# A change to a kernel

A Trainium2 kernel in raw Bass. Each change is traced through the code before it is run; then its result is given, and at the end why.

## The inputs

From the reference program:

~~~python
D_MODEL = 1024
BATCH = 1
SEQ = 1024
DEPTH = 1
GRID_W = 64
WIN_R = 8
WIN_C = 16
NA_HEADS = 8
NA_HEAD_DIM = D_MODEL // 16
NA_WIDTH = NA_HEADS * NA_HEAD_DIM
GLA_HEADS = 4
GLA_DK = D_MODEL // 16
GLA_DV = D_MODEL // 8
GLA_KEY_WIDTH = GLA_HEADS * GLA_DK
GLA_VAL_WIDTH = GLA_HEADS * GLA_DV
GLA_RANK = 16
GLA_TAU = 16.0
HGRN_HEADS = 4
HGRN_DK = 128
HGRN_DV = D_MODEL // 8
HGRN_KEY_WIDTH = HGRN_HEADS * HGRN_DK
HGRN_VAL_WIDTH = HGRN_HEADS * HGRN_DV
CHUNK = 16
N_BRANCHES = 3
PROJ_SIZES = (NA_WIDTH, NA_WIDTH, NA_WIDTH,
              GLA_KEY_WIDTH, GLA_KEY_WIDTH, GLA_VAL_WIDTH, GLA_VAL_WIDTH, 2 * GLA_RANK,
              HGRN_KEY_WIDTH, 2 * HGRN_KEY_WIDTH, HGRN_VAL_WIDTH, HGRN_VAL_WIDTH,
              N_BRANCHES * D_MODEL)
PROJ_WIDTH = sum(PROJ_SIZES)
FFN_HIDDEN = ((8 * D_MODEL // 3 + 255) // 256) * 256
N_MOD = 6
RMS_EPS = 1e-6
NEG_INF = -1e30
F_FLOOR = 1e-30
kernel_name = 'hybrid_na_gla_hgrn2_encoder'
_drawn_inputs = setup_inputs
def setup_inputs(seed: int = 0) -> dict:
    key = jax.random.key(seed)
    ks = jax.random.split(key, 24)
    nrm = lambda k, shape, scale: jax.random.normal(k, shape, jnp.float32) * scale
    return {
        'x': nrm(ks[0], (BATCH, SEQ, D_MODEL), 1.0),
        'c': nrm(ks[1], (BATCH, D_MODEL), 1.0),
        'w_ada': nrm(ks[2], (DEPTH, D_MODEL, N_MOD * D_MODEL), D_MODEL ** -0.5),
        'b_ada': nrm(ks[3], (DEPTH, N_MOD * D_MODEL), 0.02),
        'norm1_w': 1.0 + nrm(ks[4], (DEPTH, D_MODEL), 0.02),
        'w_in': nrm(ks[5], (DEPTH, D_MODEL, PROJ_WIDTH), D_MODEL ** -0.5),
        'na_rpb': nrm(ks[6], (DEPTH, NA_HEADS, 2 * WIN_R - 1, 2 * WIN_C - 1), 0.1),
        'gla_lr_up': nrm(ks[7], (DEPTH, 2, GLA_RANK, GLA_KEY_WIDTH), GLA_RANK ** -0.5),
        'gla_lr_bias': nrm(ks[8], (DEPTH, 2, GLA_KEY_WIDTH), 0.02),
        'gla_norm_w': 1.0 + nrm(ks[9], (DEPTH, GLA_DV), 0.02),
        'hgrn_lb_logits': nrm(ks[10], (DEPTH, 2 * HGRN_KEY_WIDTH), 1.0),
        'hgrn_norm_w': 1.0 + nrm(ks[11], (DEPTH, HGRN_DV), 0.02),
        'w_proj_na': nrm(ks[12], (DEPTH, NA_WIDTH, D_MODEL), NA_WIDTH ** -0.5),
        'w_proj_gla': nrm(ks[13], (DEPTH, GLA_VAL_WIDTH, D_MODEL), GLA_VAL_WIDTH ** -0.5),
        'w_proj_hgrn': nrm(ks[14], (DEPTH, HGRN_VAL_WIDTH, D_MODEL), HGRN_VAL_WIDTH ** -0.5),
        'w_out': nrm(ks[15], (DEPTH, D_MODEL, D_MODEL), D_MODEL ** -0.5),
        'norm2_w': 1.0 + nrm(ks[16], (DEPTH, D_MODEL), 0.02),
        'w_ffn_gate': nrm(ks[17], (DEPTH, D_MODEL, FFN_HIDDEN), D_MODEL ** -0.5),
        'w_ffn_up': nrm(ks[18], (DEPTH, D_MODEL, FFN_HIDDEN), D_MODEL ** -0.5),
        'w_ffn_down': nrm(ks[19], (DEPTH, FFN_HIDDEN, D_MODEL), FFN_HIDDEN ** -0.5),
        'final_norm_w': 1.0 + nrm(ks[20], (D_MODEL,), 0.02),
    }
def setup_inputs(seed=0):
    import zlib
    import numpy as np
    out = dict(_drawn_inputs(seed))
    spreads = {}
    factors = {'norm1_w': 4.489,
     'na_rpb': 79.175,
     'gla_lr_bias': 22.076,
     'gla_norm_w': 25.45,
     'hgrn_norm_w': 26.31,
     'norm2_w': 17.354,
     'final_norm_w': 24.605}
    for name, (base, spread) in spreads.items():
        noise = np.random.default_rng([zlib.crc32(name.encode()), seed]).standard_normal(out[name].shape)
        drawn = base * np.exp(spread * noise) if base else spread * noise
        out[name] = __import__('jax').numpy.asarray(drawn.astype(out[name].dtype))
    for name, factor in factors.items():
        out[name] = (out[name] * factor).astype(out[name].dtype)
    return out
~~~

## The kernel

This version passes the check below. Parts that the changes do not touch are left out, as marked.

~~~python
import concourse.bass as bass
from concourse import mybir
from contextlib import ExitStack
F32 = mybir.dt.float32
F32R = mybir.dt.float32r
U8 = mybir.dt.uint8
ACT = mybir.ActivationFunctionType
ALU = mybir.AluOpType
P = 128
D_MODEL = 1024
T = 1024
KD = 8
HALF = 512
NC = 8
LEVELS = [64, 32, 16, 8, 4, 2, 1]
NQ = 2 * len(LEVELS)
NADA = 16
EPS = 1e-6
F_FLOOR = 1e-30
LN_SPLIT = 2.0 ** -50
KF = 11
# ... lines 22 to 40 stand in the diff
    "diff_ready": (0, dict(hgrn_in=2, hgrn=NQ + 2, hgrn_last=NQ, gla=2 + NQ)),
    "exp_ready": (0, dict(hgrn=2 + NQ, gla=2 + NQ)),
    "ksum_ready": (0, dict(hgrn=1)),
    "kdec_ready": (0, dict(hgrn=2, gla=2)),
# ... lines 45 to 51 left out
    "acc_ready": (0, dict(out=2, dn1=2)),
    "sum_done": (0, dict(n2=1, fin=1)),
    "rstd_ready": (0, dict(pre=1, n2=1, fin=1)),
    "norm_ready": (0, dict(pre=8, n2=8, fin=8)),
# ... lines 56 to 78 stand in the diff
    "y_st1": (0, dict(out=1, dn0=1)),
    "out_st": (0, dict(fin=8)),
}
# ... lines 82 to 87 stand in the diff
    for name, (first, per) in PLAN.items():
        n, base[name] = first, {}
        for st in TRIPS:
            base[name][st] = n
            n += TRIPS[st] * per.get(st, 0)
    ctx = ExitStack()
    with ctx:
        sems = {k: ctx.enter_context(nc.semaphore(k)) for k in PLAN if k != "tile"}
        sem = lambda name: ctx.enter_context(nc.semaphore(name))
# ... lines 97 to 108 left out
        pool_step, dve_step = sem("pool_step"), sem("dve_step")
        lr_ld = sem("lr_ld")
        cmask_ld = sem("cmask_ld")
        class Pass:
            def __init__(self, e, stage, i=0):
                self.e, self.st, self.i, self.n = e, stage, i, {}
            def at(self, name, n):
                return base[name][self.st] + PLAN[name][1].get(self.st, 0) * self.i + n
            def up(self, name):
                self.n[name] = self.n.get(name, 0) + 1
                return sems[name]
            def wait(self, name, n):
                v = self.at(name, n)
                if isinstance(v, int) and v <= 0:
                    return
                self.e.wait_ge(sems[name], v)
            def wait_dma(self, name, n):
                v = self.at(name, n) * 16
                if isinstance(v, int) and v <= 0:
                    return
                self.e.wait_ge(sems[name], v)
            def tile(self, j):
                return self.at("tile", j)
            def tile_half(self, j):
                b, k = base["tile"][self.st], TILES[self.st]
                return b // 2 + (k // 2) * self.i + j // 2
            def wait_evac(self, j):
                self.e.wait_ge(tile_free[j % 2], self.tile_half(j) + 1)
            def wait_tile(self, j):
                self.e.wait_ge(tile_done, self.tile(j) + 1)
            def free_tile(self, ins, j):
                ins.then_inc(tile_free[j % 2], 1)
                self.wait_evac(j)
            def own(self, ins, name):
                ins.then_inc(self.up(name), 1)
                self.e.wait_ge(sems[name], self.at(name, self.n[name]))
            def free(self, ins, name, use):
                ins.then_inc(sems[name], 1)
                self.e.wait_ge(sems[name], self.at(name, use + 1))
            def end(self):
                for k, v in self.n.items():
                    TALLY[(k, self.st)] = v
# ... lines 151 to 154 left out
        def at(name, offset, shape, dt=F32):
# ... lines 156 to 162 left out
        WR = sb("WR", [P, 2, 2, KF, P], F32R)
        RAW = sb("RAW", [P, 2, KF, P])
        hs_at = place[0]
        HS = sb("HS", [P, 16, T], F32R)
# ... lines 167 to 169 left out
        BIG = at("BIG", z_at, [P, 24, T], F32R)
        px_at = z_at + 22 * T * 4
        PX = at("PX", px_at, [P, 2, NC, P + 1])
        CB = at("CB", px_at + 2 * NC * (P + 1) * 4, [P, T])
        LR = at("LR", px_at + (2 * NC * (P + 1) + T) * 4, [32, T])
        sb("rest_of_LR", [P, 16])
        PRM = sb("PRM", [P, NPRM])
        MOD = sb("MOD", [P, 48])
        SCL = sb("SCL", [P, 2, KD])
        MT = sb("MT", [P, 8])
# ... lines 180 to 182 left out
        CM = sb("CM", [P, 2, P])
        LUP = sb("LUP", [32, 2, P])
        AN = sb("AN", [P, 2, NC])
        SM = sb("SM", [P, 16])
        MASKF = at("MASKF", hs_at + 10 * T * 4, [P, len(LEVELS), P])
        ONES, IDENT = CM[:, 0, :], CM[:, 1, :]
        zt = lambda k: ZT[:, k, :]
        PD = [ctx.enter_context(nc.psum_tensor(f"PD{j}", [P, T], F32)) for j in range(2)]
        PG = ctx.enter_context(nc.psum_tensor("PG", [P, T], F32))
        PM = ctx.enter_context(nc.psum_tensor("PM", [P, T], F32))
        gates_dr = nc.dram_tensor("gates_scratch", [24, P, T], F32).ap()
        o_dr = nc.dram_tensor("o_scratch", [12, P, T], F32).ap()
        y_dr = nc.dram_tensor("y_scratch", [8, P, T], F32).ap()
        lr_dr = nc.dram_tensor("lr_scratch", [32, T], F32).ap()
        bias_dr = nc.dram_tensor("bias_scratch", [8, P, 14 * 64], F32).ap()
        Q, K0, K1, F0, F1, V, G = range(7)
        XB = [7, 8, 9, 10]
        A0, VT0, KT0, KT1, QD0, QD1, S0, S1, GB = 11, 12, 13, 14, 15, 16, 17, 18, 19
        LNX = KT1
        QRAW = KT0
        gV = [K1, V]
        gG = [G, 19]
# ... lines 205 to 208 left out
        def px_view(d, s):
            lo = 1 - d
            nb = P // (2 * s)
            v = PX[:, d, :, lo:lo + P].rearrange("p c (b t) -> p c b t", t=2 * s)
            r = PX[:, d, :, s:s + 2 * s * (nb - 1) + 1:2 * s] if nb > 1 else PX[:, d, :, s:s + 1]
            r = r.rearrange("p c (b o) -> p c b o", o=1).to_broadcast([P, NC, nb, 2 * s])
# ... lines 215 to 221 stand in the diff
        NTI = at("NTI", z_at + 9216 * 4, [P, 2, 5 * P])
        NCM = at("NCM", z_at + 10496 * 4, [P, 64 + 5 * P])
        def na_step(k):
            t = k % 8
            us = range(0, 4) if t < 2 else range(4, 8) if t > 5 else range(t - 2, t + 3)
            return k // 8, t, list(us)
# ... lines 228 to 230 left out
        def _(sp):
            sp.dma_start(PRM[:, :], prm).then_inc(const_ld, 16)
            sp.dma_start(CM[:, :, :], cmat).then_inc(const_ld, 16)
            sp.dma_start(MASKF[:, :, :], masks).then_inc(const_ld, 16)
            sp.dma_start(CB[:, :], cvec.to_broadcast([P, T])).then_inc(const_ld, 16)
            for k in range(4):
                sp.dma_start(ZT[:, 4 * k:4 * k + 4, :], w_ada[:, 4 * k:4 * k + 4, :]).then_inc(ada_pre[k], 16)
                if k == 0:
                    sp.dma_start(ZT[:, 16:24, :], xt).then_inc(x_ld, 16)
                    sp.dma_start(RAW[:, 1, 0:KD, :], w_lr).then_inc(w_raw[1], 16)
            def load(c, j, src):
# ... lines 242 to 259 stand in the diff
                    c = Pass(sp, st, i)
                    for j in range(per):
                        load(c, j, src[bass.ds(i * per + j, 1)])
        @block.gpsimd
        def _(pool):
            pool.sem_inc(w_raw[0], 16)
# ... lines 266 to 270 left out
            def split(slot, kt, n, half, inc):
                pool.wait_ge(w_raw[slot], 16 * (half + 1))
                if not (isinstance(n, int) and n - 1 <= 0):
                    pool.wait_ge(tile_done, n - 1)
                pool.sem_inc(pool_step, 1)
                raw, hi, lo = RAW[:, slot, 0:kt, :], WR[:, slot, 0, 0:kt, :], WR[:, slot, 1, 0:kt, :]
                pool.tensor_copy(hi, raw).then_inc(w_hi, inc)
# ... lines 278 to 284 stand in the diff
                    for j in range(2):
                        split(j, kt, i * 2 + (b + j), i + b // 2, 1)
        @block.tensor
        def _(pe):
            def dense(c, j, kt, mov, lo_at, each=None):
                pe.wait_ge(w_ready, c.tile(j) + 1)
                pe.wait_ge(tile_free[j % 2], c.tile_half(j))
                s = j % 2
                for k in range(kt):
                    if each is not None:
                        Pass(pe, each[0]).wait("lo_ready", each[1] + k + 1)
                    for n, (w, x) in enumerate(((0, 0), (0, lo_at), (1, 0))):
                        for h in range(2):
                            last = pe.matmul(PD[s][:, h * HALF:(h + 1) * HALF], WR[:, s, w, k, :],
                                             mov[:, k + x, h * HALF:(h + 1) * HALF],
                                             start=(k == 0 and n == 0), stop=(k == kt - 1 and n == 2))
                last.then_inc(tile_done, 1)
            def sum_squares(c, src):
                for ct in range(KD):
                    c.wait("sq_ready", ct + 1)
                    for h in range(2):
                        last = pe.matmul(PG[:, h * HALF:(h + 1) * HALF], ONES, src(ct)[:, h * HALF:(h + 1) * HALF],
                                         start=(ct == 0), stop=(ct == KD - 1))
                    last.then_inc(c.up("sq_used"), 1)
            def total(c, acc):
                for h in range(2):
                    last = pe.matmul(PG[:, h * HALF:(h + 1) * HALF], ONES, acc[:, h * HALF:(h + 1) * HALF],
                                     start=True, stop=True)
                last.then_inc(c.up("sum_done"), 1)
# ... lines 314 to 317 left out
            for k in range(KD):
                c.wait("lo_ready", k + 1)
                for n, (w, x) in enumerate(((0, 0), (0, KD), (1, 0))):
                    for h in range(2):
                        last = pe.matmul(PD[1][:, h * HALF:(h + 1) * HALF], WR[:, 1, w, k, :],
# ... lines 323 to 326 left out
            def turn(c, src, use):
                c.wait("misc_free", use)
                for n in range(NC):
                    last = pe.transpose(PM[:, n * P:(n + 1) * P], src[:, n * P:(n + 1) * P], IDENT)
                last.then_inc(c.up("misc_done"), 1)
# ... lines 332 to 350 left out
            def states(c, use, d, heads):
                c.wait("misc_free", use)
                KT = zt(KT0 + d)
# ... lines 354 to 358 left out
            def outputs(c, use, rows, vt, a):
                c.wait("misc_free", use)
                for n in range(NC):
# ... lines 362 to 367 left out
                    for m, (l, r) in enumerate(terms):
                        last = pe.matmul(PM[:, cols], l, r, start=(m == 0), stop=(m == len(terms) - 1))
                last.then_inc(c.up("misc_done"), 1)
            def head_sums(c, use, nth, sq):
                c.wait("osq_ready", nth + 1)
                for h in range(2):
                    c.wait(f"gram_free{h}", use)
                    pe.matmul(PG[:, h * HALF:(h + 1) * HALF], ONES, zt(sq)[:, h * HALF:(h + 1) * HALF],
                              start=True, stop=True).then_inc(c.up("gram_done"), 1)
# ... lines 377 to 381 left out
            def hgrn_head(c):
# ... lines 383 to 389 left out
                c.wait("misc_free", 3)
# ... lines 391 to 400 left out
                outputs(c, 5, ALL, VT0, A0)
                head_sums(c, 8, 0, A0)
                c.end()
            with pe.Fori(0, TRIPS["hgrn"]) as i:
# ... lines 405 to 412 stand in the diff
                    c.wait("misc_free", d)
                    for h in range(2):
# ... lines 415 to 426 stand in the diff
                c.wait("misc_free", 6)
                for d in range(2):
                    states(c, 6 + d, d, list(zip(ROWS, gVT)))
                    gram(c, d, zt(K0), zt(Q), ROWS[d])
                for l in range(len(LEVELS)):
# ... lines 432 to 483 stand in the diff
                for j in range(6):
                    dense(c, j, 4, BIG[:, 8 * (j % 3):8 * (j % 3) + 8, :], 4, ("mid", 4 * (j % 3)))
            with pe.Fori(0, TRIPS["out"]) as i:
                c = Pass(pe, "out", i)
# ... lines 488 to 507 left out
        def _(act):
            act.sem_inc(sems["gram_free0"], 1)
            act.sem_inc(sems["gram_free1"], 1)
            act.sem_inc(sems["misc_free"], 1)
            act.sem_inc(sems["mod_ready"], 1)
            for m in range(3):
                act.sem_inc(sems[f"gate_st{m}"], 16)
            act.sem_inc(sems["o_st"], 16)
            act.sem_inc(tile_free[0], 1)
# ... lines 517 to 534 left out
            for ct in range(KD):
                c.wait("norm_ready", ct + 1)
                c.own(A(HS[:, ct, :], zt(16 + ct), ACT.Identity, bias=MOD[:, ct:ct + 1], scale=SCL[:, 0, ct:ct + 1]), "hi_ready")
            act.wait_ge(tile_done, 2)
            c.own(A(zt(0)[0:32, :], PD[1][0:32, :], ACT.Copy), "act_own")
            act.sem_inc(tile_free[1], 1)
# ... lines 541 to 547 stand in the diff
            def decays(c, d):
                c.wait("diff_ready", EARLY[c.st] + d + 1)
                x, lo = zt(XB[d]), 1 - d
                dst = zt(QD0) if d == 0 else zt(F1)
# ... lines 552 to 554 left out
            def level_exp(c, q):
                s = LEVELS[q // 2]
                c.wait("diff_ready", EARLY[c.st] + 2 + q + 1)
# ... lines 558 to 560 left out
            def store_gate(c, j, m, row, gb):
                c.wait_tile(j)
                c.wait_dma(f"gate_st{m}", c.n.get(f"gate_st{m}", 0))
                c.free_tile(A(zt(gb), PD[j % 2][:, :], ACT.Sigmoid), j)
                act.dma_start(gates_dr[bass.ds(row, 1)].rearrange("n p t -> (n p) t"), zt(gb)
                              ).then_inc(c.up(f"gate_st{m}"), 16)
            def head_out(c, use, nth, ob, sq, rb, gu):
                c.wait("misc_done", use + 1)
# ... lines 569 to 572 left out
                act.sem_inc(sems["gram_free0"], 1)
                act.sem_inc(sems["gram_free1"], 1)
                c.own(A(zt(rb), zt(rb), ACT.Exp, scale=-0.5), "orstd_ready")
            def store_o(c, nth, row, ob):
                c.wait("o_ready", nth + 1)
                act.dma_start(o_dr[bass.ds(row, 1)].rearrange("n p t -> (n p) t"), zt(ob)).then_inc(c.up("o_st"), 16)
            def raw_tile(c, j, dst):
                c.wait_tile(j)
                c.free_tile(A(zt(dst), PD[j % 2][:, :], ACT.Copy), j)
# ... lines 582 to 603 left out
            def decay_tile(c, j, d):
# ... lines 605 to 607 left out
                act.sem_inc(c.up("f_ready"), 1)
# ... lines 609 to 612 left out
            def fill_head(c, j):
                if j < 4:
                    store_gate(c, j, j - 1, c.i * 3 + (j - 1), GB + j - 1)
                elif j < 6:
                    if j == 5:
                        decay_ln(c, 0)
                    c.wait_dma(f"gate_st{j - 4}", 1)
# ... lines 620 to 629 left out
            raw_tile(c, 3, V)
            c.end()
            with act.Fori(0, TRIPS["hgrn"]) as i:
                hgrn_head(Pass(act, "hgrn", i), i, fill_head)
# ... lines 634 to 652 stand in the diff
                    c.own(A(x, x, ACT.Exp, scale=-1.0), "act_own")
# ... lines 654 to 666 stand in the diff
                for hh in range(2):
                    for h in range(2):
                        c.wait("gram_done", 2 * hh + h + 1)
                        c.free(A(zt(gA[hh])[:, h * HALF:(h + 1) * HALF], PG[:, h * HALF:(h + 1) * HALF], ACT.Copy, scale=2.0),
# ... lines 671 to 719 stand in the diff
            for n in range(12):
                if n % 4 == 0:
                    act.wait_ge(o_ld[n // 4], 16)
                c.own(A(BIG[:, 8 * (n // 4) + n % 4, :], H2[:, n, :], ACT.Copy), "hi_ready")
            c.end()
            with act.Fori(0, TRIPS["merge"]) as i:
                c = Pass(act, "merge", i)
                for j in range(6):
                    act.wait_ge(tile_free[j % 2], c.tile_half(j))
                    act.dma_start(zt(24 + j % 2), gates_dr[bass.ds(i * 6 + j, 1)].rearrange("n p t -> (n p) t")
                                  ).then_inc(c.up(f"in_ld{j % 2}"), 16)
# ... lines 731 to 736 left out
            with act.Fori(0, TRIPS["out"]) as i:
                c = Pass(act, "out", i)
                for j in range(2):
                    act.wait_ge(tile_free[j], c.tile_half(j))
                    act.dma_start(zt(24 + j), xt[:, bass.ds(i * 2 + j, 1), :].rearrange("p n t -> p (n t)")
                                  ).then_inc(c.up(f"in_ld{j}"), 16)
                for j in range(2):
                    x1 = ZT[:, bass.ds(i * 2 + (16 + j), 1), :].rearrange("p n t -> p (n t)")
                    c.wait_evac(j)
                    act.dma_start(y_dr[bass.ds(i * 2 + j, 1)].rearrange("n p t -> (n p) t"), x1
                                  ).then_inc(c.up(f"y_st{j}"), 16)
# ... lines 748 to 801 left out
        def _(dve):
# ... lines 803 to 875 left out
            def carry(c, use, d):
                c.wait("misc_done", use + 1)
                S = chunked(zt(S0 + d))
                ps = chunked(PM[:, :])
                order = list(range(0, 7)) if d == 0 else list(range(7, 0, -1))
                for m, n in enumerate(order):
                    to = S[:, n + 1 if d == 0 else n - 1, :]
                    if m == 0:
                        ins = dve.tensor_copy(to, ps[:, n, :])
                    else:
                        ins = stt(to, S[:, n, :], AN[:, d, n:n + 1], ps[:, n, :], ALU.mult, ALU.add)
                    if m == len(order) - 1:
                        c.free(ins, "misc_free", use)
                    else:
                        c.own(ins, "dve_own")
# ... lines 891 to 907 left out
            def hgrn_head(c, i, last):
# ... lines 909 to 918 left out
                for q in range(NQ):
                    level_products(c, q, K0, K1)
                    if q == 0:
                        carry(c, 4, 1)
                        c.wait("gram_free0", 1)
                        c.wait("gram_free1", 1)
# ... lines 925 to 951 left out
            cumulate(c, 0)
            cumulate(c, 1)
            c.end()
# ... lines 955 to 962 stand in the diff
                    f, x = zt(F0 + d), zt(XB[d])
                    c.own(stt(x, f, -1.0, f, ALU.mult, ALU.max), "ln_in")
                for d in range(2):
                    c.wait("ln_out", d + 1)
                    f = zt(F0 + d)
# ... lines 968 to 987 stand in the diff
                        if q >= 2:
                            c.wait("gram_done", 4 * (q // 2 + 1))
# ... lines 990 to 1037 stand in the diff
                at = 8 * (n // 4) + n % 4
                c.wait("hi_ready", n + 1)
                c.own(tt(BIG[:, at + 4, :], H2[:, n, :], BIG[:, at, :].bitcast(F32), ALU.subtract), "lo_ready")
            c.end()
# ... lines 1042 to 1112 left out
def kernel(**inputs):
# ... lines 1114 to 1125 left out
    w_ada = a["w_ada"][0].T.reshape(48, P, D_MODEL).transpose(1, 0, 2)
    w = a["w_in"][0]
    w_lr = np.concatenate([w[:, 3072:3104], np.zeros((D_MODEL, P - 32), w.dtype)], axis=1)
    w_lr = pieces(w_lr)[0]
    order = []
    gate = [5664 + (2 - g % 3) * D_MODEL + (g // 3) * P for g in range(24)]
    head = [[3616 + P * h, 4128 + P * h, 3104 + P * h, 4640 + P * h] for h in range(4)]
# ... lines 1133 to 1143 stand in the diff
    w_out = pieces(a["w_out"][0])
    wg, wu, wd = pieces(a["w_ffn_gate"][0]), pieces(a["w_ffn_up"][0]), pieces(a["w_ffn_down"][0])
    w_up = np.stack([wg, wu], axis=1).reshape(2, 2 * KF, P, KD, P)
    w_dn = np.stack([wd[:, :, 0:KF], wd[:, :, KF:2 * KF]])
    lup = np.zeros((2, 32, 2, P), w.dtype)
# ... lines 1149 to 1180 left out
~~~

## The check

Each version is built for the chip and then run in the instruction-level simulator with its race detector on. The run must end, and the outputs must be finite and agree with the reference within bounds. A version can fail by a data race, a semaphore race, a deadlock, NaN or inf, wrong values, a read of memory that it has not written, or a refusal by the build. The simulator fills memory that was never written with NaN and refuses most reads of bytes that still belong to an earlier tile. The race detector takes semaphore waits and drains, with what follows from them, as order. Queue order serves between TensorE's matmuls and transposes, except in the row-tile case below; on another engine it does not order a compute instruction's write after an earlier compute instruction's read, whatever the distance. It also counts as data races, when nothing orders them, two engines on one PSUM bank and 32-partition quadrant, reads included; two matmuls from different row tiles of one tiling mode into one bank and quadrant; and two Pool instructions in which different Q7 cores both read or both write the same 16 partitions, the cores being counted from each operand's start partition. A wait on an engine's compute instruction covers its earlier compute instructions. Most reads of SBUF or PSUM bytes last written under another tensor's name are refused, padding included.

## Change 1, to the kernel above

~~~diff
--- before.py
+++ after.py
@@ -22,19 +22,20 @@
 NEG_INF = -1e30
 PC_C, PC_BADA, PC_N1, PC_N2, PC_NF, PC_GN, PC_HN, PC_LB, PC_ZB = 0, 8, 56, 64, 72, 80, 81, 82, 90
 NPRM = 94
-TRIPS = dict(pre=1, hgrn_in=1, hgrn=3, hgrn_last=1, gla=2, na=4, mid=1, merge=4, mid2=1, out=4, n2=1, up0=11, dn0=4, up1=11, dn1=4, fin=1)
-TILES = dict(pre=2, hgrn_in=4, hgrn=8, hgrn_last=8, gla=8, na=4, merge=6, out=2, up0=2, dn0=2, up1=2, dn1=2)
+TRIPS = dict(pre=1, hgrn_in=1, hgrn=3, hgrn_last=1, gla0=1, gla1=1, na=2, mid=1, merge=4, mid2=1, out=4, n2=1, up0=11, dn0=4, up1=11, dn1=4, fin=1)
+TILES = dict(pre=2, hgrn_in=4, hgrn=8, hgrn_last=8, gla0=10, gla1=10, na=6, merge=6, out=2, up0=2, dn0=2, up1=2, dn1=2)
 PLAN = {
     "tile": (0, TILES),
     "gram_done": (0, dict(hgrn=18, gla=36)),
-    "gram_free0": (1, dict(hgrn=9, gla=18, na=1)),
+    "gram_free0": (1, dict(hgrn=9, gla=18, na=2)),
     "gram_free1": (1, dict(hgrn=9, gla=18)),
-    "misc_done": (0, dict(hgrn=6, gla=10, na=1)),
-    "misc_free": (1, dict(hgrn=6, gla=10, na=1)),
-    "dve_own": (0, dict(pre=37, hgrn_in=26, hgrn=56, hgrn_last=30, gla=50, na=27, merge=2, mid2=1, n2=10)),
+    "misc_done": (0, dict(hgrn=6, gla=10, na=2)),
+    "misc_free": (1, dict(hgrn=6, gla=10, na=2)),
+    "dve_own": (0, dict(pre=37, hgrn_in=26, hgrn=56, hgrn_last=30, gla=50, na=54, merge=2, mid2=1, n2=10)),
     "act_own": (0, dict(pre=4, hgrn_in=4, hgrn=23, hgrn_last=19, gla=22, n2=1, fin=1)),
     "param_ready": (0, dict(pre=1)),
     "sig_ready": (0, dict(hgrn=2, gla=2)),
+    "qk_ready": (0, dict(gla1=2)),
     "f_ready": (0, dict(hgrn_in=2, hgrn=2, hgrn_last=0)),
     "ln_in": (0, dict(hgrn_in=2, hgrn=2, hgrn_last=0, gla=2)),
     "ln_out": (0, dict(hgrn_in=2, hgrn=2, hgrn_last=0, gla=2)),
@@ -56,23 +57,23 @@
     "hi_ready": (0, dict(pre=8, mid=12, mid2=8, n2=8, up0=1, up1=1)),
     "lo_ready": (0, dict(pre=8, mid=12, mid2=8, n2=8, up0=1, up1=1)),
     "merged": (0, dict(merge=2)),
-    "s_done": (0, dict(na=16)),
-    "s_read": (0, dict(na=16)),
-    "pv_done": (0, dict(na=1)),
-    "max_ready": (0, dict(na=16)),
-    "p_exp": (0, dict(na=16)),
-    "p_norm": (0, dict(na=16)),
-    "pt_done": (0, dict(na=16)),
-    "pt_ready": (0, dict(na=16)),
-    "ada_ld0": (0, dict(na=1)),
-    "ada_ld1": (0, dict(na=1)),
-    "mod_ready": (1, dict(na=1)),
+    "s_done": (0, dict(na=32)),
+    "s_read": (0, dict(na=32)),
+    "pv_done": (0, dict(na=2)),
+    "max_ready": (0, dict(na=32)),
+    "p_exp": (0, dict(na=32)),
+    "p_norm": (0, dict(na=32)),
+    "pt_done": (0, dict(na=32)),
+    "pt_ready": (0, dict(na=32)),
+    "ada_ld0": (0, dict(na=2)),
+    "ada_ld1": (0, dict(na=2)),
+    "mod_ready": (1, dict(na=2)),
     "lup_ld": (0, dict(gla=1)),
-    "bias_ld": (0, dict(na=1)),
-    "o_st": (1, dict(hgrn=1, gla=2, na=1)),
-    "gate_st0": (1, dict(hgrn=1, hgrn_last=3, gla=1, na=1)),
-    "gate_st1": (1, dict(hgrn=1, hgrn_last=2, gla=1)),
-    "gate_st2": (1, dict(hgrn=1, hgrn_last=2)),
+    "bias_ld": (0, dict(na=2)),
+    "o_st": (1, dict(hgrn=1, gla=2, na=2)),
+    "gate_st0": (1, dict(hgrn=1, hgrn_last=3, gla0=1, gla1=2)),
+    "gate_st1": (1, dict(hgrn=1, hgrn_last=2, gla0=1, gla1=2)),
+    "gate_st2": (1, dict(hgrn=1, hgrn_last=2, gla1=2)),
     "in_ld0": (0, dict(merge=3, out=1, dn0=1, dn1=1)),
     "in_ld1": (0, dict(merge=3, out=1, dn0=1, dn1=1)),
     "y_st0": (0, dict(out=1, dn0=1)),
@@ -82,6 +83,8 @@
 for _, per in PLAN.values():
     if "hgrn" in per:
         per.setdefault("hgrn_last", per["hgrn"])
+    if "gla" in per:
+        per["gla0"] = per["gla1"] = per.pop("gla")
 TALLY = {}
 def trunk(nc, cvec, prm, masks, cmat, cmask, xt, w_ada, w_lr, w_in, w_proj, w_out, w_up, w_dn, lup, rpb, out):
     base = {}
@@ -215,7 +218,7 @@
             return v, r
         def px_last(d):
             return PX[:, d, :, P:P + 1].to_broadcast([P, NC, P])
-        NQT, NK, NV, NVT, NGB, NW = 0, 1, 2, 3, 11, 14
+        NQT, NK, NV, NVT, NW = 0, 1, 2, 3, 14
         NS = at("NS", z_at + 4 * T * 4, [P, 3, 5 * P])
         NPT = at("NPT", z_at + 6 * T * 4, [P, 2, 5 * P])
         NTR = at("NTR", z_at + 7424 * 4, [P, 2, 14 * 64])
@@ -242,18 +245,18 @@
                 sp.wait_ge(w_ready, c.tile(j) - 1)
                 sp.dma_start(RAW[:, j % 2, 0:src.shape[2], :], src.rearrange("n p k m -> p (n k) m")
                              ).then_inc(w_raw[j % 2], 16)
-            for st in ("hgrn_in", "hgrn", "hgrn_last", "gla", "na"):
+            for st in ("hgrn_in", "hgrn", "hgrn_last", "gla0", "gla1", "na"):
                 per, first = TILES[st], base["tile"][st] - TILES["pre"]
                 with sp.Fori(0, TRIPS[st]) as i:
                     c = Pass(sp, st, i)
                     for j in range(per):
                         load(c, j, w_in[bass.ds(i * per + (first + j), 1)])
-                        if st == "na" and j == 3:
-                            c.wait("mod_ready", 0)
+                        if st == "na" and j % 3 == 2:
+                            c.wait("mod_ready", j // 3)
                             c.wait_evac(0)
                             for a in range(2):
                                 sp.dma_start(ZT[:, NW + 4 * a:NW + 4 * a + 4, :],
-                                             w_ada[:, bass.ds(i * 8 + (NADA + 4 * a), 4), :]).then_inc(sems[f"ada_ld{a}"], 16)
+                                             w_ada[:, bass.ds(i * 16 + (NADA + 8 * (j // 3) + 4 * a), 4), :]).then_inc(sems[f"ada_ld{a}"], 16)
             for st, src, per in (("merge", w_proj, 6), ("out", w_out, 2), ("up0", w_up[0], 2), ("dn0", w_dn[0], 2),
                                  ("up1", w_up[1], 2), ("dn1", w_dn[1], 2)):
                 with sp.Fori(0, TRIPS[st]) as i:
@@ -278,7 +281,7 @@
                 pool.wait_ge(w_hi, n + 1)
                 pool.tensor_tensor(lo, raw, hi.bitcast(F32), ALU.subtract).then_inc(w_ready, inc)
             split(1, KD, 1, 0, 2)
-            for st, kt in (("hgrn_in", 8), ("hgrn", 8), ("hgrn_last", 8), ("gla", 8), ("na", 8), ("merge", 4), ("out", 8), ("up0", 8), ("dn0", KF),
+            for st, kt in (("hgrn_in", 8), ("hgrn", 8), ("hgrn_last", 8), ("gla0", 8), ("gla1", 8), ("na", 8), ("merge", 4), ("out", 8), ("up0", 8), ("dn0", KF),
                            ("up1", 8), ("dn1", KF)):
                 with pool.Fori(0, TRIPS[st] * TILES[st] // 2) as i:
                     b = base["tile"][st]
@@ -405,8 +408,7 @@
                 hgrn_head(Pass(pe, "hgrn", i))
             hgrn_head(Pass(pe, "hgrn_last"))
             ROWS = [slice(0, 64), slice(64, 128)]
-            with pe.Fori(0, TRIPS["gla"]) as i:
-                c = Pass(pe, "gla", i)
+            def gla_pair(c, first, fills):
                 c.wait_dma("lup_ld", 1)
                 pe.wait_ge(lr_ld, 16)
                 for d in range(2):
@@ -415,12 +417,12 @@
                         last = pe.matmul(PM[:, h * HALF:(h + 1) * HALF], LUP[:, d, :], LR[:, h * HALF:(h + 1) * HALF],
                                          start=True, stop=True)
                     last.then_inc(c.up("misc_done"), 1)
-                for j in range(4):
+                for j in range(first + 2):
                     dense(c, j, KD, HS, KD)
                 for hh in range(2):
-                    c.wait_evac(2 + hh)
+                    c.wait_evac(first + hh)
                     turn(c, zt(gV[hh]), 2 + hh)
-                dense(c, 4, KD, HS, KD)
+                dense(c, first + 2, KD, HS, KD)
                 for d in range(2):
                     c.wait("kdec_ready", d + 1)
                     turn(c, zt(F0 + d), 4 + d)
@@ -432,52 +434,54 @@
                     c.wait("x_ready", 2 * l + 2)
                     for hh in range(2):
                         level(c, 2 + 2 * l + hh, l, ROWS[hh])
-                    if l in (1, 3, 5):
-                        dense(c, 5 + l // 2, KD, HS, KD)
+                    if l < fills:
+                        dense(c, first + 3 + l, KD, HS, KD)
                 for hh in range(2):
                     c.wait("attn_ready", hh + 1)
                     outputs(c, 8 + hh, ROWS[hh], gVT[hh], gA[hh])
                     head_sums(c, 16 + hh, hh, XB[2 + hh])
                 c.end()
+            gla_pair(Pass(pe, "gla0"), 2, 5)
+            gla_pair(Pass(pe, "gla1"), 0, 7)
             with pe.Fori(0, TRIPS["na"]) as i:
                 c = Pass(pe, "na", i)
-                for j in range(3):
-                    dense(c, j, KD, HS, KD)
-                c.wait_evac(2)
-                turn(c, zt(NV), 0)
-                dense(c, 3, KD, HS, KD)
-                c.wait("misc_free", 1)
-                c.wait_evac(2)
-                c.wait_evac(3)
-                c.wait("gram_free0", 0)
-                c.wait("gram_free1", 0)
-                for k in range(19):
-                    if k < 16:
-                        if k >= 2:
-                            c.wait("s_read", k - 1)
-                        head, t, us = na_step(k)
-                        rows, n = ROWS[head], len(us) * P
-                        for lo in range(0, n, HALF):
-                            hi = min(n, lo + HALF)
-                            last = pe.matmul(PD[k % 2][:, lo:hi], zt(NQT)[rows, t * P:(t + 1) * P],
-                                             zt(NK)[rows, us[0] * P + lo:us[0] * P + hi], start=True, stop=True)
-                        last.then_inc(c.up("s_done"), 1)
-                    if 2 <= k <= 17:
-                        c.wait("p_norm", k - 1)
+                for u in range(2):
+                    for j in range(3 * u, 3 * u + 3):
+                        dense(c, j, KD, HS, KD)
+                    c.wait_evac(3 * u + 2)
+                    turn(c, zt(NV), u)
+                    c.wait("misc_free", u + 1)
+                    c.wait_evac(3 * u + 1)
+                    c.wait("gram_free0", u)
+                    if u == 0:
+                        c.wait("gram_free1", 0)
+                    for k in range(19):
+                        if k < 16:
+                            if k >= 2:
+                                c.wait("s_read", 16 * u + k - 1)
+                            head, t, us = na_step(k)
+                            rows, n = ROWS[head], len(us) * P
+                            for lo in range(0, n, HALF):
+                                hi = min(n, lo + HALF)
+                                last = pe.matmul(PD[k % 2][:, lo:hi], zt(NQT)[rows, t * P:(t + 1) * P],
+                                                 zt(NK)[rows, us[0] * P + lo:us[0] * P + hi], start=True, stop=True)
+                            last.then_inc(c.up("s_done"), 1)
+                        if 2 <= k <= 17:
+                            c.wait("p_norm", 16 * u + k - 1)
+                            if k >= 3:
+                                c.wait("pt_ready", 16 * u + k - 2)
+                            for m in range(len(na_step(k - 2)[2])):
+                                last = pe.transpose(PM[:, m * P:(m + 1) * P], NS[:, (k - 2) % 3, m * P:(m + 1) * P], IDENT)
+                            last.then_inc(c.up("pt_done"), 1)
                         if k >= 3:
-                            c.wait("pt_ready", k - 2)
-                        for m in range(len(na_step(k - 2)[2])):
-                            last = pe.transpose(PM[:, m * P:(m + 1) * P], NS[:, (k - 2) % 3, m * P:(m + 1) * P], IDENT)
-                        last.then_inc(c.up("pt_done"), 1)
-                    if k >= 3:
-                        c.wait("pt_ready", k - 2)
-                        head, t, us = na_step(k - 3)
-                        rows = ROWS[head]
-                        for m, u in enumerate(us):
-                            last = pe.matmul(PG[rows, t * P:(t + 1) * P], zt(NVT)[:, u * P + rows.start:u * P + rows.stop],
-                                             NPT[:, (k - 3) % 2, m * P:(m + 1) * P],
-                                             start=(m == 0), stop=(m == len(us) - 1))
-                last.then_inc(c.up("pv_done"), 1)
+                            c.wait("pt_ready", 16 * u + k - 2)
+                            head, t, us = na_step(k - 3)
+                            rows = ROWS[head]
+                            for m, u in enumerate(us):
+                                last = pe.matmul(PG[rows, t * P:(t + 1) * P], zt(NVT)[:, u * P + rows.start:u * P + rows.stop],
+                                                 NPT[:, (k - 3) % 2, m * P:(m + 1) * P],
+                                                 start=(m == 0), stop=(m == len(us) - 1))
+                    last.then_inc(c.up("pv_done"), 1)
                 c.end()
             with pe.Fori(0, TRIPS["merge"]) as i:
                 c = Pass(pe, "merge", i)
@@ -541,7 +545,7 @@
             act.dma_start(lr_dr, zt(0)[0:32, :]).then_inc(lr_st, 16)
             act.wait_ge(lr_st, 16)
             c.end()
-            EARLY = dict(hgrn=-2, hgrn_last=-2, gla=0)
+            EARLY = dict(hgrn=-2, hgrn_last=-2, gla0=0, gla1=0)
             def evac_turned(c, dst, use, nth):
                 c.wait("misc_done", nth)
                 c.free(A(dst, PM[:, :], ACT.Copy), "misc_free", use)
@@ -634,19 +638,21 @@
             hgrn_head(Pass(act, "hgrn_last"), 3, lambda c, j: store_gate(c, j, (j - 1) % 3, 9 + (j - 1), GB + (j - 1) % 3))
             act.dma_start(LR[:, :], lr_dr).then_inc(lr_ld, 16)
             for m in range(3):
-                Pass(act, "gla").wait_dma(f"gate_st{m}", 0)
-            Pass(act, "gla").wait_dma("o_st", 0)
-            with act.Fori(0, TRIPS["gla"]) as i:
-                c = Pass(act, "gla", i)
-                act.dma_start(LUP[:, :, :], lup[bass.ds(i, 1)].rearrange("n r d m -> (n r) d m")
+                Pass(act, "gla0").wait_dma(f"gate_st{m}", 0)
+            Pass(act, "gla0").wait_dma("o_st", 0)
+            def gla_pair(c, i, first, fill):
+                act.dma_start(LUP[:, :, :], lup[i]
                               ).then_inc(c.up("lup_ld"), 16)
                 for d in range(2):
                     c.wait("misc_done", d + 1)
-                    c.free(A(zt(F0 + d), PM[:, :], ACT.Identity, bias=PRM[:, bass.ds(i + (PC_ZB + 2 * d), 1)]), "misc_free", d)
-                c.wait_tile(0)
-                c.free_tile(A(zt(Q), PD[0][:, :], ACT.Copy, scale=0.125), 0)
-                c.wait_tile(1)
-                c.free_tile(A(zt(K0), PD[1][:, :], ACT.Copy), 1)
+                    c.free(A(zt(F0 + d), PM[:, :], ACT.Identity, bias=PRM[:, i + PC_ZB + 2 * d:i + PC_ZB + 2 * d + 1]), "misc_free", d)
+                if i == 0:
+                    c.wait_tile(0)
+                    c.free_tile(A(zt(Q), PD[0][:, :], ACT.Copy, scale=0.125), 0)
+                    raw_tile(c, 1, K0)
+                else:
+                    c.own(A(zt(Q), zt(QRAW), ACT.Copy, scale=0.125), "qk_ready")
+                    c.own(A(zt(K0), zt(V), ACT.Copy), "qk_ready")
                 for d in range(2):
                     c.wait("ln_in", d + 1)
                     x = zt(XB[d])
@@ -654,13 +660,12 @@
                     c.own(A(x, x, ACT.Ln, bias=EP[:, 1:2]), "ln_out")
                 for hh in range(2):
                     c.wait_dma(f"gate_st{hh}", 0)
-                    c.wait_tile(2 + hh)
-                    c.free_tile(A(zt(gV[hh]), PD[hh][:, :], ACT.Copy), 2 + hh)
+                    raw_tile(c, first + hh, gV[hh])
                 for hh in range(2):
                     evac_turned(c, zt(gVT[hh]), 2 + hh, 3 + hh)
                 for d in range(2):
                     decays(c, d)
-                c.wait_tile(4)
+                c.wait_tile(first + 2)
                 c.own(A(zt(gG[0]), PD[0][:, :], ACT.Sigmoid), "sig_ready")
                 for d in range(2):
                     evac_turned(c, zt(KT0 + d), 4 + d, 5 + d)
@@ -671,49 +676,53 @@
                                f"gram_free{h}", hh)
                 for q in range(NQ):
                     level_exp(c, q)
-                    if q == 6:
-                        c.wait_tile(5)
+                    if q == 5:
+                        c.wait_tile(first + 3)
                         c.own(A(zt(gG[1]), PD[1][:, :], ACT.Sigmoid), "sig_ready")
-                    if q == 10:
-                        store_gate(c, 6, 0, i * 2 + 16, gV[0])
-                store_gate(c, 7, 1, i * 2 + 17, gV[1])
+                    elif q > 5 and q % 2:
+                        fill(c, first + 3 + (q - 5) // 2)
+                for j in range(first + 8, TILES[c.st]):
+                    fill(c, j)
                 for hh in range(2):
                     head_out(c, 8 + hh, hh, F0 + hh, XB[2 + hh], XB[hh], 16 + hh)
-                    store_o(c, hh, i * 2 + (4 + hh), F0 + hh)
+                    store_o(c, hh, i * 2 + 4 + hh, F0 + hh)
                 c.wait_dma("o_st", 2)
                 c.end()
-            for m in range(2):
+            def fill_pair(c, j):
+                if j < 8:
+                    store_gate(c, j, j - 6, 16 + (j - 6), (K1, KT1)[j - 6])
+                else:
+                    raw_tile(c, j, (QRAW, V)[j - 8])
+            gla_pair(Pass(act, "gla0"), 0, 2, fill_pair)
+            gla_pair(Pass(act, "gla1"), 1, 0, lambda c, j: store_gate(c, j, (j - 4) % 3, 18 + (j - 4), (K1, KT1, KT0)[(j - 4) % 3]))
+            for m in range(3):
                 Pass(act, "na").wait_dma(f"gate_st{m}", 0)
             act.wait_ge(rpb_st, 16 * 16)
             act.dma_start(NCM[:, :], cmask).then_inc(cmask_ld, 16)
             with act.Fori(0, TRIPS["na"]) as i:
                 c = Pass(act, "na", i)
-                act.dma_start(NTR[:, :, :], bias_dr[bass.ds(i * 2, 2)].rearrange("e p x -> p e x")).then_inc(c.up("bias_ld"), 16)
-                c.wait_tile(0)
-                c.free_tile(A(zt(NQT), PD[0][:, :], ACT.Copy, scale=0.125), 0)
-                c.wait_tile(1)
-                c.free_tile(A(zt(NK), PD[1][:, :], ACT.Copy), 1)
-                c.wait_tile(2)
-                c.free_tile(A(zt(NV), PD[0][:, :], ACT.Copy), 2)
-                evac_turned(c, zt(NVT), 0, 1)
-                store_gate(c, 3, 0, i + 20, NGB)
-                for k in range(18):
-                    if k < 16:
-                        n = len(na_step(k)[2]) * P
-                        c.wait("max_ready", k + 1)
-                        p = NS[:, k % 3, 0:n]
-                        c.own(A(p, p, ACT.Exp, bias=SM[:, 4 + k % 2:5 + k % 2], accum_out=SM[:, 8 + k % 2:9 + k % 2]), "p_exp")
-                    if k >= 2:
-                        n = len(na_step(k - 2)[2]) * P
-                        c.wait("pt_done", k - 1)
-                        c.own(A(NPT[:, (k - 2) % 2, 0:n], PM[:, 0:n], ACT.Copy), "pt_ready")
-                c.wait("pv_done", 1)
-                c.free(A(zt(NV), PG[:, :], ACT.Copy), "gram_free0", 0)
-                act.dma_start(o_dr[bass.ds(i + 8, 1)].rearrange("n p t -> (n p) t"), zt(NV)).then_inc(c.up("o_st"), 16)
-                c.wait_dma("o_st", 1)
-                c.end()
-            for m in range(3):
-                Pass(act, "mid").wait_dma(f"gate_st{m}", 0)
+                for u in range(2):
+                    act.dma_start(NTR[:, :, :], bias_dr[bass.ds(i * 4 + 2 * u, 2)].rearrange("e p x -> p e x")).then_inc(c.up("bias_ld"), 16)
+                    c.wait_tile(3 * u)
+                    c.free_tile(A(zt(NQT), PD[u][:, :], ACT.Copy, scale=0.125), 3 * u)
+                    raw_tile(c, 3 * u + 1, NK)
+                    raw_tile(c, 3 * u + 2, NV)
+                    evac_turned(c, zt(NVT), u, u + 1)
+                    for k in range(18):
+                        if k < 16:
+                            n = len(na_step(k)[2]) * P
+                            c.wait("max_ready", 16 * u + k + 1)
+                            p = NS[:, k % 3, 0:n]
+                            c.own(A(p, p, ACT.Exp, bias=SM[:, 4 + k % 2:5 + k % 2], accum_out=SM[:, 8 + k % 2:9 + k % 2]), "p_exp")
+                        if k >= 2:
+                            n = len(na_step(k - 2)[2]) * P
+                            c.wait("pt_done", 16 * u + k - 1)
+                            c.own(A(NPT[:, (k - 2) % 2, 0:n], PM[:, 0:n], ACT.Copy), "pt_ready")
+                    c.wait("pv_done", u + 1)
+                    c.free(A(zt(NV), PG[:, :], ACT.Copy), "gram_free0", u)
+                    act.dma_start(o_dr[bass.ds(i * 2 + (8 + u), 1)].rearrange("n p t -> (n p) t"), zt(NV)).then_inc(c.up("o_st"), 16)
+                    c.wait_dma("o_st", u + 1)
+                c.end()
             c = Pass(act, "mid")
             for b in range(3):
                 act.dma_start(H2[:, 4 * b:4 * b + 4, :], o_dr[4 * b:4 * b + 4].rearrange("n p t -> p n t")).then_inc(o_ld[b], 16)
@@ -955,8 +964,7 @@
             with dve.Fori(0, TRIPS["hgrn"]) as i:
                 hgrn_head(Pass(dve, "hgrn", i), i, False)
             hgrn_head(Pass(dve, "hgrn_last"), 3, True)
-            with dve.Fori(0, TRIPS["gla"]) as i:
-                c = Pass(dve, "gla", i)
+            def gla_pair(c, first):
                 own = lambda ins: c.own(ins, "dve_own")
                 for d in range(2):
                     c.wait("misc_free", d + 1)
@@ -968,20 +976,24 @@
                     own(stt(f, f, 0.0, zt(XB[d]), ALU.min, ALU.subtract))
                     own(ts(f, f, 1.0 / 16.0, None, ALU.mult))
                     cumulate(c, d)
-                c.wait_evac(0)
-                c.wait_evac(1)
+                if first:
+                    c.wait_evac(0)
+                    c.wait_evac(1)
+                else:
+                    c.wait("qk_ready", 2)
                 decayed(c, K0, K0)
                 c.wait("sig_ready", 1)
-                c.free_tile(tt(zt(gG[0]), zt(gG[0]), PD[0][:, :], ALU.mult), 4)
+                c.free_tile(tt(zt(gG[0]), zt(gG[0]), PD[0][:, :], ALU.mult), first + 2)
                 level_diff(c, 0)
                 level_diff(c, 1)
                 carry(c, 6, 0)
-                carry(c, 7, 1)
-                c.wait("gram_free0", 2)
-                c.wait("gram_free1", 2)
                 for q in range(NQ + 2):
                     if q < NQ:
                         level_products(c, q, K0, K0)
+                    if q == 0:
+                        carry(c, 7, 1)
+                        c.wait("gram_free0", 2)
+                        c.wait("gram_free1", 2)
                     if q >= 2 and q % 2 == 0:
                         level_select(c, q // 2 - 1, gA[0], q)
                     if q + 2 < NQ:
@@ -990,48 +1002,51 @@
                         level_diff(c, q + 2)
                     if q >= 2 and q % 2:
                         level_select(c, q // 2 - 1, gA[1], q)
-                    if q == 7:
+                    if q == 5:
                         c.wait("sig_ready", 2)
-                        c.free_tile(tt(zt(gG[1]), zt(gG[1]), PD[1][:, :], ALU.mult), 5)
+                        c.free_tile(tt(zt(gG[1]), zt(gG[1]), PD[1][:, :], ALU.mult), first + 3)
                 for hh in range(2):
                     c.own(dve.memset(SM[:, 15:16], 0.0), "attn_ready")
                 for hh in range(2):
                     finish_head(c, hh, F0 + hh, XB[hh], gG[hh], PC_GN)
                 c.end()
+            gla_pair(Pass(dve, "gla0"), 2)
+            gla_pair(Pass(dve, "gla1"), 0)
             dve.wait_ge(cmask_ld, 16)
             with dve.Fori(0, TRIPS["na"]) as i:
                 c = Pass(dve, "na", i)
                 own = lambda ins: c.own(ins, "dve_own")
-                c.wait_dma("bias_ld", 1)
-                tr = NTR[:, :, :].rearrange("p e (r k) -> p (e r) k", k=64)
-                cm = NCM[:, 0:64].rearrange("p (o k) -> p o k", o=1).to_broadcast([P, 28, 64])
-                own(tt(tr, tr, cm, ALU.add))
-                for e in range(2):
-                    own(tt(NTI[:, e, :], NTR[:, e, P:6 * P], NCM[:, 64:64 + 5 * P], ALU.add))
-                for k in range(17):
-                    if k < 16:
-                        head, t, us = na_step(k)
-                        n = len(us) * P
-                        at = (us[0] - t + 3) * P
-                        bias = NTI[:, head, 0:n] if len(us) == 5 else NTR[:, head, at:at + n]
-                        c.wait("s_done", k + 1)
-                        dve.sem_inc(dve_step, 1)
-                        c.own(dve.tensor_tensor_reduce(NS[:, k % 3, 0:n], PD[k % 2][:, 0:n], bias, 1.0, -3.0e38, ALU.add,
-                                                       ALU.max, SM[:, k % 2:k % 2 + 1]), "s_read")
-                        c.own(ts(SM[:, 4 + k % 2:5 + k % 2], SM[:, k % 2:k % 2 + 1], -1.0, None, ALU.mult), "max_ready")
-                    if k >= 1:
-                        m, p = (k - 1) % 2, NS[:, (k - 1) % 3, 0:len(na_step(k - 1)[2]) * P]
-                        c.wait("p_exp", k)
-                        own(dve.reciprocal(SM[:, 12 + m:13 + m], SM[:, 8 + m:9 + m]))
-                        c.own(ts(p, p, SM[:, 12 + m:13 + m], None, ALU.mult), "p_norm")
-                    if 8 <= k < 16:
-                        t = k - 8
-                        if t % 4 == 0:
-                            c.wait_dma(f"ada_ld{t // 4}", 1)
+                for u in range(2):
+                    c.wait_dma("bias_ld", u + 1)
+                    tr = NTR[:, :, :].rearrange("p e (r k) -> p (e r) k", k=64)
+                    cm = NCM[:, 0:64].rearrange("p (o k) -> p o k", o=1).to_broadcast([P, 28, 64])
+                    own(tt(tr, tr, cm, ALU.add))
+                    for e in range(2):
+                        own(tt(NTI[:, e, :], NTR[:, e, P:6 * P], NCM[:, 64:64 + 5 * P], ALU.add))
+                    for k in range(17):
+                        if k < 16:
+                            head, t, us = na_step(k)
+                            n = len(us) * P
+                            at = (us[0] - t + 3) * P
+                            bias = NTI[:, head, 0:n] if len(us) == 5 else NTR[:, head, at:at + n]
+                            c.wait("s_done", 16 * u + k + 1)
                             dve.sem_inc(dve_step, 1)
-                        own(dve.tensor_tensor_reduce(zt(NW + t), zt(NW + t), CB[:, :], 1.0, 0.0, ALU.mult, ALU.add, MT[:, t:t + 1]))
-                c.own(tt(MOD[:, bass.ds(i * 8 + NADA, 8)], MT[:, :], PRM[:, bass.ds(i * 8 + (PC_BADA + NADA), 8)], ALU.add),
-                      "mod_ready")
+                            c.own(dve.tensor_tensor_reduce(NS[:, k % 3, 0:n], PD[k % 2][:, 0:n], bias, 1.0, -3.0e38, ALU.add,
+                                                           ALU.max, SM[:, k % 2:k % 2 + 1]), "s_read")
+                            c.own(ts(SM[:, 4 + k % 2:5 + k % 2], SM[:, k % 2:k % 2 + 1], -1.0, None, ALU.mult), "max_ready")
+                        if k >= 1:
+                            m, p = (k - 1) % 2, NS[:, (k - 1) % 3, 0:len(na_step(k - 1)[2]) * P]
+                            c.wait("p_exp", 16 * u + k)
+                            own(dve.reciprocal(SM[:, 12 + m:13 + m], SM[:, 8 + m:9 + m]))
+                            c.own(ts(p, p, SM[:, 12 + m:13 + m], None, ALU.mult), "p_norm")
+                        if 8 <= k < 16:
+                            t = k - 8
+                            if t % 4 == 0:
+                                c.wait_dma(f"ada_ld{t // 4}", u + 1)
+                                dve.sem_inc(dve_step, 1)
+                            own(dve.tensor_tensor_reduce(zt(NW + t), zt(NW + t), CB[:, :], 1.0, 0.0, ALU.mult, ALU.add, MT[:, t:t + 1]))
+                    c.own(tt(MOD[:, bass.ds(i * 16 + (NADA + 8 * u), 8)], MT[:, :], PRM[:, bass.ds(i * 16 + (PC_BADA + NADA + 8 * u), 8)], ALU.add),
+                          "mod_ready")
                 c.end()
             c = Pass(dve, "mid")
             for n in range(12):
@@ -1133,11 +1148,11 @@
     order += head[0]
     for h in range(4):
         order += [5152 + P * h] + (gate[3 * h:3 * h + 3] + head[h + 1] if h < 3 else gate[9:16])
-    for p in range(2):
-        order += [1536 + P * p, 1792 + P * p, 2048 + 2 * P * p, 2048 + 2 * P * p + P, 2560 + 2 * P * p, 2560 + 2 * P * p + P]
-        order += gate[16 + 2 * p:18 + 2 * p]
+    gla = [[1536 + P * p, 1792 + P * p] + [2048 + 2 * P * p, 2048 + 2 * P * p + P, 2560 + 2 * P * p, 2560 + 2 * P * p + P]
+           for p in range(2)]
+    order += gla[0] + gate[16:18] + gla[1][0:2] + gla[1][2:] + gate[18:24]
     for p in range(4):
-        order += [P * p, 512 + P * p, 1024 + P * p] + [gate[20 + p]]
+        order += [P * p, 512 + P * p, 1024 + P * p]
     w_in = pieces(np.concatenate([w[:, o:o + P] for o in order], axis=1))
     pr = [pieces(a[f"w_proj_{b}"][0]) for b in ("hgrn", "gla", "na")]
     w_proj = np.stack([pr[n % 3][n // 3] for n in range(24)])
~~~

### Trace

**Step 1. Hunks in order.**
- TRIPS/TILES: `gla=2` trips of 8 tiles become `gla0` and `gla1` of 10 tiles each; `na` goes from 4 trips of 4 tiles to 2 trips of 6.
- PLAN: `na` counts double, `qk_ready` is new (gla1=2), and the gate_st counts move out of `na`. A `per.pop("gla")` copies the gla counts to both new stages.
- NGB is dropped.
- SP: the stage list changes. The w_ada load now comes after tiles 2 and 5, with stride 16.
- Pool: the stage list changes.
- PE gla: becomes `gla_pair(c, first, fills)`, with dense fills after levels.
- PE na: gains an outer `for u in range(2)` around the step loop.
- ACT gla: Q and K of pair 1 are staged in QRAW and V, and gates use K1, KT1, KT0.
- ACT na: gains a `u` loop and has no gate store.
- DVE gla: `carry(c, 7, 1)` moves to q == 0, and sig_ready 2 moves to q == 5.
- DVE na: gains a `u` loop.
- Host: the column order changes.

**Step 2. Tile numbering.** Is every stage base still even and does the weight order agree? The bases are pre 0, hgrn_in 2, hgrn 6, hgrn_last 30, gla0 38, gla1 48, na 58, merge 70. The old layout also put merge at 38+16+16=70. The host order holds 4+32 columns for hgrn, then 6+2+2, then 4+6, then 12: 68 tiles, equal to 70-2. In gla0, tiles 0..9 are Q, K, V0, V1, G0, G1, gates 16 and 17, then Q and K of pair 1. In gla1 they are V0, V1, G0, G1, gates 18..23. PE runs `range(first + 2)`, `first + 2`, then `first + 3 + l`: 0..3, 4, 5..9 and 0, 1, 2, 3..9. The numbering agrees.

**Step 3. gla fills, possible cycle.** ACT handles tile first+3 at q=5, then q=7, 9, 11, 13 give first+4 .. first+7, and the tail gives 8 and 9 in gla1. PE's dense 7 of gla0 (l=2, PD[1]) needs tile 5 freed, which DVE does at q=5 after sig_ready 2. ACT gives that after `c.wait_tile(first + 3)`, issued at l=0. Dense 8 (l=3) needs tile 6, freed by ACT at q=7. Its level_exp(7) needs diff 7, which DVE makes at q=5 before the sig_ready wait. Dense 9 (l=4) needs tile 7, freed at ACT q=9, with diff 9 made at DVE q=7. In gla1, dense 8 (l=5) needs tile 6 (ACT q=11, dense at l=3) and dense 9 (l=6) needs tile 7 (ACT q=13, dense at l=4). Each dependency points backwards, so there is no cycle.

**Step 4. gla buffers.** Could ACT overwrite KT1 (gate 17) or K1 (gate 16) while PE still reads them? `store_gate` begins with `c.wait_tile(j)`. Those dense tiles come after `turn(c, zt(gV[hh]), ...)` and `states(...)` on PE, and a wait on an engine's compute instruction covers its earlier compute instructions. QRAW (KT0) and V take tiles 8 and 9 under the same rule. In gla1, `c.own(A(zt(Q), zt(QRAW)...` and `c.own(A(zt(K0), zt(V)...` read both before `raw_tile(c, first + hh, gV[hh])` rewrites V, and `own` waits for completion. The `wait_dma(f"gate_st{hh}", 0)` lines cover K1 and KT1 before they are rewritten. The gVT and gA slots are on lines left out.

**Step 5. carry at q == 0.** `level_products(c, 0, ...)` now precedes carry 7. It needs exp 0 from ACT, which follows the gram copies, hence PE's `states` for d=1, hence misc_free from carry 6. Carry 6 still precedes the loop. PE does not need carry 7 until later, so this order can run. gate_st counts: gla0 stores m=0 and m=1 once, and gla1 stores each m twice, matching PLAN.

**Step 6. na on PE, first trip.** The outer loop is `for u in range(2):`. Waits inside the k loop use `u`, for example `c.wait("s_read", 16 * u + k - 1)`. The PV part near the end of the same body reads:
`for m, u in enumerate(us):`
Python gives `for` no scope of its own, so this rebinds the outer `u`. Does any wait use it afterwards within the same pass?

Values for i=0, u=0. At k=0 and 1 the scores are issued without an s_read wait. At k=2 the waits are s_read 1 and p_norm 1. At k=3 they are s_read 2, p_norm 2, pt_ready 1, then pt_ready 1 again. Then `na_step(0)` returns t=0, us=[0, 1, 2, 3], and the inner loop ends with u=3.

At k=4 the wait is `c.wait("s_read", 16 * u + k - 1)` = 16·3+3 = 51. The base of s_read for na is 0, since no other stage has it, so PE waits for s_read ≥ 51.

**Step 7. Can s_read reach 51?** DVE increments it once per step, after `c.wait("s_done", 16 * u + k + 1)`. PE has issued s_done for k=0..3, so the count is 4. The DVE loop has its own `u`, not rebound, and at its k=4 it waits for s_done 5, which PE issues only past the wait for 51. s_read therefore stops at 4. ACT stops at max_ready 5. Even one full trip would give only 32 increments. PE, DVE and ACT wait on one another for ever.

Is there another incrementer? The printed na code increments s_read only through that `c.own(..., "s_read")`, and the PLAN entry `"s_read": (0, dict(na=32))` starts from 0. No count check intercepts it from the printed lines: `end()` records only `self.n`, which counts `up` calls, and those are unaffected by `u`.

**Step 8. Remaining na places.** The ACT and DVE loops keep `u` intact. NQT, evacuated from `PD[u]` for tile 3u, agrees with tile 3 sitting in PD[1]. NTR's second load follows `pv_done`, which is after DVE's last bias read. PD[1] reuse by dense 3 would follow p_norm 16. The w_ada starts 16·i+16+8·u+4·a reach 44, with 4 rows each, up to 48. These are sound, but PE does not get that far.

**Step 9. Weighing.** The gla restructuring closes in the printed lines, so nothing earlier is expected to be reported. The rebinding of `u` in the PE na loop makes PE wait at k=4 of the first na trip for s_read 51, while it can only reach 4. This holds on every schedule. The forecast is a hang in the na stage.

Verdict before the run: it deadlocks (chance of passing: 2 in 100).

### Result

The version deadlocked.

~~~text
DeadlockException: Deadlock detected!
simulate(): machine quiescent with 15 timeline(s) still parked — deadlock:
  Core 0: DVE waits for PE, PE waits for DVE.
  The program has branches, so an instruction said to be still to come may never run.
  Core 0: DVE is stuck at I-9716 (EventSemaphore, just before kernel.py:1034): s_done (Sem131) is 4 and must be >= 5. PE I-4631 (Matmult, kernel.py:466) adds 1 on each pass of its loop, and PE is stuck in that loop at I-4664; 31 more instructions would add to it.
  Core 0: PE is stuck at I-4664 (Matmult, kernel.py:466): s_read (Sem132) is 4 and must be >= 51. DVE I-11026 (ISA, kernel.py:1034) adds 1 on each pass of its loop, and DVE is stuck in that loop at I-9716; 31 more instructions would add to it.
  Core 0: ACT is stuck at I-7313 (Activation, kernel.py:716): max_ready (Sem134) is 4 and must be >= 5. DVE I-9666 (TensorScalarPtr, kernel.py:1036) adds 1 on each pass of its loop, and DVE is stuck in that loop at I-9716; 31 more instructions would add to it.
  Core 0: PL is stuck at I-783 (EventSemaphore, just before kernel.py:280): tile_done (Sem157) is 61 and must be >= 62. PE
~~~

## Trying a fix

Steps 6 and 7 found this fault. I-4664 is PE's k=4 wait with `u` left at 3, hence `s_read` 51 against 4. DVE's `s_done` 5 and ACT's `max_ready` 5 are consequences. The message is cut after PL's `tile_done` line. No other printed loop reuses `u` this way.

~~~diff
--- before.py
+++ after.py
@@ -478,6 +478,6 @@
                             head, t, us = na_step(k - 3)
                             rows = ROWS[head]
-                            for m, u in enumerate(us):
-                                last = pe.matmul(PG[rows, t * P:(t + 1) * P], zt(NVT)[:, u * P + rows.start:u * P + rows.stop],
+                            for m, v in enumerate(us):
+                                last = pe.matmul(PG[rows, t * P:(t + 1) * P], zt(NVT)[:, v * P + rows.start:v * P + rows.stop],
                                                  NPT[:, (k - 3) % 2, m * P:(m + 1) * P],
                                                  start=(m == 0), stop=(m == len(us) - 1))
~~~

With the key tile named `v`, `u` stays 0 or 1, so the k=4 wait of the first pass asks for `s_read` 3, already reached, and the second pass counts from 16. Operands stay the same and no count or space changes. The bank, misc and w_ada waits of the second pass close when recounted. What remains is a race or wrong value in the second pass or later stages, which the hang kept from running. Chance of passing: 87 in 100.

The patched version passed the check.

The run confirms that the name clash alone caused the hang: with `v` inside, both passes over `u` and the stages behind them end without a race and with values in bounds. It was not run on a chip. The patch cures the fault, adds no order and takes back no part of the change.

## Why change 1 failed

The deciding rule is Python's name scope: a `for` target is an ordinary name of the enclosing function, so an inner loop that uses the same name changes what the statements after it read, until the outer loop binds the name again. The old `na` stage already had `for m, u in enumerate(us):`, harmless because no wait there used `u`.

A chip would hang too (not run): the built wait values are unsatisfiable, which the Trainium skill's page on debugging hangs lists among the usual causes.

The trace in hindsight. The forecast was right. Step 6 decided it by finding the rebound name, and step 7 closed the cycle; both hold. Steps 3 to 5 lean partly on left-out lines: the bodies of `states` and `level_products`, the `level` waits and the gA and gVT slots. The patched version keeps the same tile order, staging buffers and moved `carry(c, 7, 1)` and passes, so the check raises nothing against them; that settles nothing about the chip.

To carry over. When a static loop is wrapped around an existing unrolled body that reads its variable, look for any inner `for` or assignment in that body that rebinds the name, and compute the first value built from it afterwards, be it a wait, a tile number or a slice.
